# A change to a kernel

A Trainium2 kernel in raw Bass. Each change is traced through the code before it is run; then its result is given, and at the end why.

## The inputs

From the reference program:

~~~python
D_MODEL = 1024
BATCH = 1
SEQ = 256
DEPTH = 1
N_MEM = 256
EPS = 1e-6
FOX_HEADS = 8
FOX_HEAD_DIM = 64
FOX_WIDTH = FOX_HEADS * FOX_HEAD_DIM
Q_BLOCK = 128
GDN_HEADS = 4
GDN_HEAD_DIM = 128
GDN_WIDTH = GDN_HEADS * GDN_HEAD_DIM
CONV_WIDTH = 4
CHUNK = 64
MIX_WIDTH = FOX_WIDTH + GDN_WIDTH
IN_PROJ_SIZES = (FOX_WIDTH, FOX_WIDTH, FOX_WIDTH, FOX_HEADS,
                 GDN_WIDTH, GDN_WIDTH, GDN_WIDTH, GDN_WIDTH, GDN_HEADS, GDN_HEADS)
IN_PROJ_WIDTH = sum(IN_PROJ_SIZES)
SPLIT_POINTS = tuple(np.cumsum(IN_PROJ_SIZES)[:-1].tolist())
MEM_HEADS = 4
MEM_HEAD_DIM = D_MODEL // MEM_HEADS
D_FF = 2816
FFN_RESIDUAL_WEIGHT = 0.5
CONV_WIDTH_2 = D_MODEL
CONV_TAPS = 31
DIFF_HEADS = 8
DIFF_HEAD_DIM = 64
DIFF_V_DIM = 2 * DIFF_HEAD_DIM
QK_WIDTH = DIFF_HEADS * 2 * DIFF_HEAD_DIM
ATTN_WIDTH = DIFF_HEADS * DIFF_V_DIM
ROPE_THETA = 500000.0
ROPE_DIM = DIFF_HEAD_DIM // 4
IN_SIZES = (CONV_WIDTH_2, CONV_WIDTH_2, QK_WIDTH, QK_WIDTH, ATTN_WIDTH, D_MODEL, D_MODEL)
def setup_inputs(seed=0):
    out = dict(first_inputs(seed))
    for name, value in second_inputs(seed + 1).items():
        if name != "x":
            out[name + "_2"] = value
    return out
def setup_inputs(seed=0):
    import zlib
    import numpy as np
    out = dict(_drawn_inputs(seed))
    spreads = {}
    factors = {'ffn1_post_norm': 3.338,
     'gdn_out_norm': 3.304,
     'mix_post_norm': 2.901,
     'mem_pre_norm': 3.858,
     'mem_kv_norm': 2.733,
     'mem_post_norm': 3.343,
     'ffn2_pre_norm': 4.346,
     'ffn2_post_norm': 6.842,
     'norm1_g_2': 6.874,
     'conv_dw_b_2': 64.0,
     'conv_ln_g_2': 43.695,
     'conv_ln_b_2': 64.0,
     'b_pw2_2': 64.0,
     'q_norm_g_2': 8.0,
     'k_norm_g_2': 8.0,
     'lambda_q1_2': 64.0,
     'lambda_k1_2': 64.0,
     'lambda_q2_2': 8.0,
     'lambda_k2_2': 8.0,
     'subln_g_2': 39.775,
     'norm2_g_2': 6.784,
     'router_bias_2': 8.0}
    for name, (base, spread) in spreads.items():
        noise = np.random.default_rng([zlib.crc32(name.encode()), seed]).standard_normal(out[name].shape)
        drawn = base * np.exp(spread * noise) if base else spread * noise
        out[name] = __import__('jax').numpy.asarray(drawn.astype(out[name].dtype))
    for name, factor in factors.items():
        out[name] = (out[name] * factor).astype(out[name].dtype)
    return out
~~~

## The kernel

This version passes the check below. Parts that the changes do not touch are left out, as marked.

~~~python
from contextlib import ExitStack
import math
import numpy as np
import concourse.bass as bass
from concourse import mybir
F32 = mybir.dt.float32
F32R = mybir.dt.float32r
I32 = mybir.dt.int32
ALU = mybir.AluOpType
ACT = mybir.ActivationFunctionType
AX = mybir.AxisListType
P = 128
D = 1024
DC = D // P
S = 256
T = S // P
EPS = 1e-6
D_FF = 2816
FB = 256
NF = D_FF // FB
N_EXP = 64
NS = 4
SLOT = DC * 512 + 2 * D
LOADS = 3
PEEL = 2
STAGES = "ABCDEF"
NEG = -1e30
LEVELS = 6
ARENA = 16448
class Steps:
    def __init__(self, eng, own):
        self.eng, self.own, self.count = eng, own, {}
    def __call__(self, ins, sem=None):
        sem = self.own if sem is None else sem
        self.count[sem.name] = self.count.get(sem.name, 0) + 1
# ... lines 36 to 39 left out
        self.eng, self.full, self.free, self.n = eng, full, free, 0
    def fill(self):
        if self.n >= 8:
            self.eng.wait_ge(self.free, self.n - 7)
        self.n += 1
        return (self.n - 1) % 8
    def take(self):
        self.n += 1
        self.eng.wait_ge(self.full, self.n)
        return (self.n - 1) % 8
# ... lines 50 to 65 left out
def program(nc, A, out, ctx):
    sems = {}
    def sem(name):
        if name not in sems:
            sems[name] = ctx.enter_context(nc.semaphore(name))
        return sems[name]
    def sb(name, shape, dt=F32):
        return ctx.enter_context(nc.sbuf_tensor(name, shape, dt))
    ring = [sb(f"ring{i}", [P, SLOT]) for i in range(NS)]
    wide = [r[:, 0:DC * 512].rearrange("p (c n) -> p c n", c=DC) for r in ring]
    down = [r[:, DC * 512:SLOT].rearrange("p (f n) -> p f n", f=2) for r in ring]
    h = sb("h", [P, T, D])
    xn = sb("xn", [P, T, D])
    xT = sb("xT", [P, DC, S])
    ident = sb("ident", [P, P])
    tri1 = sb("tri1", [P, 2 * P])
    tri, ones = tri1[:, 0:P], tri1[:, P:2 * P]
# ... lines 83 to 91 left out
    sm = sb("sm", [P, 528])
    gainb = [sb(f"gainb{i}", [P, D]) for i in range(2)]
    preg = sb("preg", [P, 5, DC])
    arena = sb("arena", [P, ARENA])
    ps = [ctx.enter_context(nc.psum_tensor(f"bank{i}", [P, 512], F32)) for i in range(8)]
    hybrid_gates = nc.dram_tensor("hybrid_gates", [2, P, T, D], F32).ap()
    def view(t, start, shape):
        v = t[:, start:start + int(np.prod(shape))]
        names = "abcd"[:len(shape)]
        if len(shape) > 1:
            v = v.rearrange(f"p ({' '.join(names)}) -> p {' '.join(names)}",
                            **{k: s for k, s in zip(names, shape)})
        return v
    def carve(start, *shape):
        end = start + int(np.prod(shape))
        assert end <= ARENA, (start, shape)
        return view(arena, start, shape), end
    def every(ap, *shape):
        for _ in shape:
            ap = ap.unsqueeze(1)
        return ap.to_broadcast([ap.shape[0], *shape, ap.shape[-1]])
    def along(ap, n):
        ap = ap.unsqueeze(len(ap.shape))
        return ap.to_broadcast([*ap.shape[:-1], n])
    psum_full, psum_free = sem("psum_full"), sem("psum_free")
# ... lines 117 to 125 left out
    release = []
# ... lines 127 to 161 left out
        def pass_on(self, n):
            for _ in range(n):
                self.q.n += 1
                passed.append(((self.q.n - 1) % 8, self.q.n))
            self.do.count[psum_free.name] = self.do.count.get(psum_free.name, 0) + n
# ... lines 167 to 188 left out
        def take(self):
            b, full = passed[self.own]
            self.own += 1
            self.eng.wait_ge(psum_full, full)
            return b
# ... lines 194 to 224 left out
        part = {1.0: eps, 0.5: eps4}[weight]
# ... lines 226 to 332 left out
        for _ in range(2):
# ... lines 334 to 350 left out
        how = "(c p) n -> p c n" if natural else "(p c) n -> p c n"
        return weight(name).rearrange(how, c=DC)[:, :, lo:lo + n]
# ... lines 353 to 355 left out
        def load(self, parts):
            b = self.block
            self.block += 1
            if b >= NS:
                self.eng.wait_ge(*release[b - NS])
            pairs = parts(b % NS)
            assert len(pairs) == LOADS
            for dst, src in pairs:
                self.eng.dma_start(dst, src).then_inc(loaded[b % NS], 16)
# ... lines 365 to 393 left out
        return [sem(f"{tag}_{x}") for x in ("gu_full", "silu_set", "hidden_set", "down_done")]
# ... lines 395 to 420 left out
        gu_full, _, hidden_set, down_done = ff_sems(tag)
        _, low_set = ff_weight_sems(tag)
        assert pe.q.n % 8 == 4
        def second(a, j, first, last):
            b = a + NS * j
            pe.eng.wait_ge(hidden_set, 2 * b + 2)
            pe.eng.wait_ge(low_set[2], b + 1)
            for f in range(2):
                for t in range(T):
                    for i, (w, x) in enumerate(PAIRS):
                        for m in range(2):
                            ins = pe.eng.matmul(
                                ff_bank(t, m)[:], ff_h[x][:, a % 2, f, t * P:(t + 1) * P],
                                (last_down if last else ff_w[2])[w][:, f, m * 512:(m + 1) * 512],
                                start=first and f == 0 and i == 0,
                                stop=last and f == 1 and i == 2, skip_group_check=True)
            ins.then_inc(down_done, 1)
# ... lines 438 to 470 left out
        gu_full, silu_set, hidden_set, down_done = ff_sems(tag)
        high_set, _ = ff_weight_sems(tag)
# ... lines 473 to 494 left out
    def vec_ff(v, tag, n, base, gate_loaded=None):
        _, silu_set, hidden_set, down_done = ff_sems(tag)
# ... lines 497 to 534 left out
        base = []
# ... lines 536 to 584 left out
    STAGE_PARTS = {"A": dense("ffn1", 0, True), "D": dense("ffn2", 4, False)}
    FH, FD = 8, 64
    GH, GD, CH = 4, 128, 64
# ... lines 588 to 597 left out
    def mixer():
# ... lines 599 to 610 left out
        softT, _ = carve(0, 3 * FH, P)
# ... lines 612 to 652 left out
        def pe_part(pe):
# ... lines 654 to 771 left out
            for n in range(chunks):
# ... lines 773 to 797 left out
                ins.then_inc(psum_full, 1)
# ... lines 799 to 1052 left out
    def memory():
        MH, HC = 4, 2
# ... lines 1055 to 1072 left out
        def vec_squares(v):
            v.eng.wait_ge(loaded[mem_block[0] % NS], 16 * LOADS * (mem_block[0] // NS + 1))
# ... lines 1075 to 1101 left out
        def pe_part(pe):
# ... lines 1103 to 1113 left out
            for t in range(T):
                for hd in range(0, MH, 2):
# ... lines 1116 to 1121 left out
                    ins.then_inc(psum_full, 1)
            for t in range(T):
                pe.get()
                for hd in range(0, MH, 2):
# ... lines 1126 to 1131 left out
                    ins.then_inc(psum_full, 1)
            pe.get()
            for c in range(0, DC, 2):
# ... lines 1135 to 1140 left out
                ins.then_inc(psum_full, 1)
# ... lines 1142 to 1147 left out
            def take(dst, n):
                for c in range(0, DC, 2):
                    b = v.q.take()
                    do(e.tensor_copy(dst[:, c:c + 2, :], view(ps[b], 0, (2, S))), psum_free)
# ... lines 1152 to 1213 left out
    SHIFT1, SCALE1, GATE1, SHIFT2, SCALE2, GATE2 = range(6)
    parts_E = xT[:].rearrange("p (n k) s -> p n (k s)", n=4)
    group_heads = sb("group_heads", [P, 1])
    BIAS0 = ARENA - D
    bias_rows, _ = carve(BIAS0, D)
# ... lines 1219 to 1223 left out
    def pe_mod_parts(pe, which, halves=(0, 1)):
        for n in halves:
            w = wide[pe.slot()]
            b = pe.q.fill()
            for c in range(DC):
                k = c % GROUPS4
                rows = slice(32 * k, 32 * (k + 1))
                ins = pe.eng.matmul(ps[b][rows, :], cT[:, c:c + 1].to_broadcast([P, 32]),
                                    w[:, c, :], start=c < GROUPS4, stop=c >= DC - GROUPS4)
            ins.then_inc(psum_full, 1)
            pe.released()
    def pe_mod_sums(pe, which, parts, halves=(0, 1)):
        for n in halves:
# ... lines 1237 to 1240 left out
            pe.eng.matmul(ps[b][:], group_heads[:].to_broadcast([P, P]), parts[:, n, :],
                          start=False, stop=True).then_inc(psum_full, 1)
    def pe_mod(pe, which, parts, halves=(0, 1)):
        pe_mod_parts(pe, which, halves)
        pe_mod_sums(pe, which, parts, halves)
# ... lines 1246 to 1252 left out
    def vec_mod_parts(v, parts, halves=(0, 1)):
        for n in halves:
            b = v.q.take()
            v.do(v.eng.tensor_copy(parts[:, n, :], ps[b][:]), psum_free)
            v.feed()
# ... lines 1258 to 1265 left out
    def vec_ada_norm(v, scale, shift):
# ... lines 1267 to 1276 left out
        v.eng.sem_inc(gain_used, 1)
# ... lines 1278 to 1285 left out
    def vec_gated_product(v, bank, gate):
        for t in range(T):
            tiles = [bank(t, n) for n in range(2)]
            for n in range(2):
                at = slice(n * 512, (n + 1) * 512)
# ... lines 1291 to 1293 left out
    def hybrid():
        TAPS, MAPS, HD, HEADS = 31, 16, 64, 8
# ... lines 1296 to 1344 left out
        def pool_part(eng, g, gains_before):
# ... lines 1346 to 1350 left out
            eng.dma_start(bias_rows[6:7], A["b_pw2_2"]).then_inc(bias_loaded, 16)
# ... lines 1352 to 1354 left out
        def pe_part(pe):
            mm, tr = pe.eng.matmul, pe.eng.transpose
# ... lines 1357 to 1364 left out
            ins.then_inc(psum_full, 1)
# ... lines 1366 to 1373 left out
            for t in range(T):
                for c in range(0, DC, 4):
# ... lines 1376 to 1379 left out
                    ins.then_inc(psum_full, 1)
# ... lines 1381 to 1390 left out
            for t in range(T):
                kw = (t + 1) * P
                for maps in bank_heads(t, MAPS):
# ... lines 1394 to 1399 left out
                    ins.then_inc(psum_full, 1)
            for t in range(T):
                pe.get()
                blocks = [(hd, k) for hd in range(HEADS) for k in range(t + 1)]
                for i in range(0, len(blocks), 4):
# ... lines 1405 to 1408 left out
                    ins.then_inc(psum_full, 1)
                pe.get()
                for h0 in range(0, HEADS, 4):
# ... lines 1412 to 1417 left out
                    ins.then_inc(psum_full, 1)
# ... lines 1419 to 1423 left out
        def vec_part(v):
            e, do = v.eng, v.do
            tt, ts, cp, stt = e.tensor_tensor, e.tensor_scalar, e.tensor_copy, \
# ... lines 1427 to 1444 left out
            left = 2 * math.pi
            for bits in (2.0 ** -5, 2.0 ** -15, None):
                part = float(np.float32(left)) if bits is None else round(left / bits) * bits
# ... lines 1448 to 1450 left out
            top = float(np.nextafter(np.float32(math.pi), np.float32(0)))
# ... lines 1452 to 1485 left out
            for i in range(2):
                at = slice(i * T, (i + 1) * T)
# ... lines 1488 to 1589 left out
            e.sem_inc(arena_free, 1)
        def act_part(a):
# ... lines 1592 to 1601 left out
            for i in range(3):
                for n in range(2):
                    for t in range(T):
# ... lines 1605 to 1608 left out
                        f(dst, src, ACT.Copy).then_inc(psum_free, 1)
# ... lines 1610 to 1650 left out
        def sp_part(sp):
# ... lines 1652 to 1660 left out
        return (pe_part, vec_part, act_part, sp_part), pool_part
    if "E" in STAGES:
# ... lines 1663 to 1688 stand in the diff
            return parts_at(name, "arena", start, *shape), start + n
        e = 0
        tok_high, e = rounded("tokens_high", e, T, DC, P)
# ... lines 1692 to 1705 stand in the diff
        own, e = carve(e, 2, 2)
        sh_sg, e = carve(e, 2, S)
        sh_hid, e = carve(e, 2, S)
        router, e = carve(e, DC, N_EXP)
        gate2 = gainb[(len(gain_order)) % 2][:]
        scale2, e = carve(e, D)
        shift2, e = carve(e, D)
        gates, e = carve(e, T, N_EXP)
        scores, e = carve(e, T, N_EXP)
        choice, e = carve(e, T, N_EXP)
        left, e = carve(e, T, N_EXP)
        best, e = carve(e, T, GROUPS, 8)
        more, e = carve(e, T, GROUPS, GROUPS)
# ... lines 1719 to 1753 stand in the diff
        def pool_part(eng, g, load_bias):
            if not load_bias:
                eng.wait_ge(arena_free, 1)
            if load_bias:
# ... lines 1758 to 1760 left out
                eng.dma_start(bias_rows[6:7], A["b_pw2_2"]).then_inc(bias_loaded, 16)
# ... lines 1762 to 1765 left out
        def pe_part(pe):
            mm, tr, wait = pe.eng.matmul, pe.eng.transpose, pe.eng.wait_ge
# ... lines 1768 to 1773 left out
            for t in range(T):
                for c in range(DC):
                    ins = mm(ps[b][:, t * N_EXP:(t + 1) * N_EXP], xT[:, c, t * P:(t + 1) * P],
                             router[:, c, :], start=c == 0, stop=c == DC - 1)
# ... lines 1778 to 1794 stand in the diff
                        ins = mm(ps[2 * t + n][:], sh_hid[:, f, t * P:(t + 1) * P],
                                 down[s][:, f, n * 512:(n + 1) * 512], start=f == 0, stop=False,
                                 skip_group_check=True)
                return ins
            def pick(q, k):
                bank = ps[6 + k % 2]
                for n in range(2):
                    c = 2 * k + n
                    for t in range(T):
                        for x, part in enumerate((tok_high, tok_low)):
                            ins = mm(bank[:, n * 256:(n + 1) * 256], part[:, t, c, :],
                                     picks[q % 2][:, t].rearrange("p m s -> p (m s)"),
                                     start=t == 0 and x == 0, stop=t == T - 1 and x == 1)
# ... lines 1808 to 1819 stand in the diff
                wait(seated_set, i + 1)
                for t in range(T):
                    for n in range(2):
# ... lines 1823 to 1892 stand in the diff
                for j in range(2):
# ... lines 1894 to 1915 stand in the diff
            vec_ada_norm(v, scale2, shift2)
            vec_mod_parts(v, parts_F, (0,))
# ... lines 1918 to 1920 left out
            cp(gate2[:, 0:512], ps[b][:]).then_inc(psum_free, 1)
# ... lines 1922 to 1925 left out
            do(tt(tok_low[:], xn[:].rearrange("p t (q c) -> p t c q", c=DC),
                  tok_high[:].bitcast(F32), ALU.subtract), tokens_low_set)
            b = v.q.take()
# ... lines 1929 to 1934 stand in the diff
            do(ts(seat[:, 1, :, 0], seat[:, 0, :, 0], float(P), None, ALU.add))
            v.answer()
# ... lines 1937 to 1951 left out
            for t in range(T):
                by_group = choice[:, t].rearrange("p (g e) -> p g e", g=GROUPS)
                do(tt(by_group, by_group, along(rank[:, t], PER), ALU.add))
# ... lines 1955 to 2025 stand in the diff
                    do(tt(y_low[:, n, :], ps[6 + n][:], y_high[:, n, :].bitcast(F32),
                          ALU.subtract), y_low_set)
            wait(routed_done, 1)
            vec_gated_product(v, ff_bank, gate2)
        def act_part(a):
# ... lines 2031 to 2035 left out
               tokens_high_set)
# ... lines 2037 to 2042 stand in the diff
            def pack(n):
                q, k = n // 4, n % 4
                wait(pick_full, n + 1)
                do(f(packed[q % 2][:, 2 * k:2 * k + 2, :], view(ps[6 + k % 2], 0, (2, 256)),
# ... lines 2047 to 2057 stand in the diff
                    wait(y_full, 2 * i + n + 1)
                    do(f(y_high[:, n, :], ps[6 + n][:], ACT.Copy), y_high_set)
        def sp_part(sp):
# ... lines 2061 to 2063 left out
            wait = sp.eng.wait_ge
            gu = A["w_exp_gu_2"].rearrange("l e (p c) n -> (l e) p c n", c=DC)
            dn = A["w_exp_down_2"].rearrange("l e (f p) n -> (l e) p f n", p=P)
            sg_ = weight("w_sh_gu_2").rearrange("(p c) n -> p c n", c=DC)
# ... lines 2068 to 2113 stand in the diff
    def _(eng):
        pe = Pe(eng)
        eng.wait_ge(consts, 1)
        for i, (pe_part, _, _, _) in enumerate(stages):
# ... lines 2118 to 2122 left out
    def _(eng):
# ... lines 2124 to 2127 left out
        for i, (_, vec_part, _, _) in enumerate(stages):
# ... lines 2129 to 2133 left out
    def _(eng):
# ... lines 2135 to 2138 left out
        for i, (_, _, act_part, _) in enumerate(stages):
# ... lines 2140 to 2149 left out
    def _(eng):
        g = Steps(eng, g_step)
        def select(ap, pattern, base, mult, op, fill):
            g(eng.affine_select(out=ap, in_=ap, pattern=pattern, compare_op=op, fill=fill,
                                base=base, channel_multiplier=mult))
        half = slice(0, P // 2)
# ... lines 2156 to 2163 left out
        eng.sem_inc(consts, 1)
# ... lines 2165 to 2180 left out
        for k in range(LEVELS):
            w = 1 << k
            part = levels[:, k, :].rearrange("p (i c) -> p i c", c=2 * w)[:, :, w:2 * w]
# ... lines 2184 to 2191 stand in the diff
        for k, name in enumerate(gain_order):
            if k >= 2:
# ... lines 2194 to 2201 left out
    def _(eng):
        sp = Sp(eng)
        eng.dma_start(h[:], A["x"].rearrange("b (t p) d -> p (b t) d", p=P)).then_inc(x_loaded, 16)
        for _, _, _, sp_part in stages:
# ... lines 2206 to 2219 left out
~~~

## The check

Each version is built for the chip and then run in the instruction-level simulator with its race detector on. The run must end, and the outputs must be finite and agree with the reference within bounds. A version can fail by a data race, a semaphore race, a deadlock, NaN or inf, wrong values, a read of memory that it has not written, or a refusal by the build. The simulator fills memory that was never written with NaN and refuses most reads of bytes that still belong to an earlier tile.

## Change 1, to the kernel above

~~~diff
--- before.py
+++ after.py
@@ -1663,26 +1663,10 @@
         STAGE_PARTS["E"], pool_E = hybrid()
     def experts():
         GROUPS, PER, TOP_GROUPS, SCALE = 8, 8, 4, 2.5
-        SEATS, OVER, PAIRED = 64, 32, 2
-        COLS = N_EXP + OVER
-        NPAIR = COLS // 2
-        NQUAD = COLS // 4
-        AHEAD = 2
-        LATE = [(13 * x) % OVER for x in range(OVER)]
-        quads, one, two = [], 0, 0
-        for q in range(NQUAD):
-            late = 0 if q < AHEAD else \
-                (q - AHEAD + 1) * OVER // (NQUAD - AHEAD) - (q - AHEAD) * OVER // (NQUAD - AHEAD)
-            first = slice(0, 4, 2) if late == 2 else slice(0, 4 - late)
-            after = slice(1, 4, 2) if late == 2 else slice(4 - late, 4)
-            quads.append((one, 4 - late, first, N_EXP + two, late, after))
-            one, two = one + 4 - late, two + late
-        assert (one, two) == (N_EXP, OVER)
-        column = [0] * COLS
-        for q, (c0, n0, at0, c1, n1, at1) in enumerate(quads):
-            for c, n, at in ((c0, n0, at0), (c1, n1, at1)):
-                for k, m in enumerate(range(4)[at][:n]):
-                    column[4 * q + m] = c + k
+        SEATS, LANES, STEPS = 32, 4, 32
+        COLS = LANES * STEPS
+        NOCT = STEPS // 2
+        ROUND = 1.5 * 2 ** 23
         def rounded(name, start, *shape):
             n = int(np.prod(shape))
             assert start + n <= ARENA
@@ -1692,14 +1676,16 @@
         tok_low, e = rounded("tokens_low", e, T, DC, P)
         picks, seated, y_high = [None] * 2, [None] * 2, None
         for i in range(2):
-            picks[i], e = rounded(f"picks{i}", e, T, 4, SEATS)
+            picks[i], e = rounded(f"picks{i}", e, T, 2 * LANES, SEATS)
             seated[i], e = rounded(f"seated{i}", e, S)
+        tables0 = e
         y_high, e = rounded("y_high", e, 2, 512)
         y_low, e = rounded("y_low", e, 2, 512)
         sg, e = carve(e, 256)
         hid, e = carve(e, 256)
         hidT, e = carve(e, 2, P)
         turn, e = carve(e, T, COLS)
+        turn64, e = carve(e, T, N_EXP)
         seat, e = carve(e, T, COLS, 2)
         count1, e = carve(e, P)
         token1, e = carve(e, S)
@@ -1719,35 +1705,46 @@
         bias64, e = carve(e, N_EXP)
         parts_F, e = carve(e, 2, 512)
         assert e <= BIAS0
-        turnT = view(arena, BIAS0, (S,))
-        gatesT = view(arena, BIAS0 + S, (S,))
-        late_of = view(arena, BIAS0 + 2 * S, (OVER,))
-        before = view(arena, BIAS0 + 2 * S + OVER, (OVER,))
-        late_turn = view(arena, BIAS0 + 2 * S + 2 * OVER, (OVER,))
+        ties, x = carve(tables0, N_EXP)
+        order, x = carve(x, N_EXP)
+        number, x = carve(x, N_EXP + 2)
+        block, x = carve(x, 2, STEPS, LANES)
+        under, x = carve(x, 2, STEPS, LANES)
+        blocks, x = carve(x, 2, STEPS, LANES)
+        again, x = carve(x, STEPS, LANES)
+        offset, x = carve(x, STEPS, LANES)
+        turnT, x = carve(x, S)
+        gatesT, x = carve(x, S)
+        assert x <= tables0 + 2 * D
         gsum, rank, total = view(sm, 0, (T, GROUPS)), view(sm, 16, (T, GROUPS)), \
             view(sm, 32, (T,))
-        many, blocks, upto, since = (view(sm, 40 + 2 * i, (2,)) for i in range(4))
-        late_rows = view(sm, 48, (OVER,))
-        late_no = sb("late_block_numbers", [P, OVER])
-        live = sb("block_has_tokens", [1, COLS], I32)
-        late_expert = sb("late_block_expert", [1, OVER], I32)
+        upto, since, share, start = view(sm, 40, (4,)), view(sm, 44, (1,)), view(sm, 45, (1,)), \
+            view(sm, 46, (2,))
+        rows = view(sm, 64, (2 * COLS,))
+        expert_at = sb("block_expert", [1, COLS], I32)
+        fresh = sb("block_is_new", [1, COLS], I32)
         packed = [x[:].rearrange("p a b -> p (a b)").rearrange("p (c n) -> p c n", c=DC)
                   for x in (xn, xT)]
         router_loaded = sem("router_loaded")
         tokens_high_set, tokens_low_set = sem("tokens_high_set"), sem("tokens_low_set")
         shared_full, shared_silu = sem("shared_gu_full"), sem("shared_silu_set")
         shared_hid, shared_done = sem("shared_hidden_set"), sem("shared_down_done")
-        mask_set, rank_full = sem("expert_mask_set"), sem("expert_rank_full")
-        tables_set, tables_full = sem("late_tables_set"), sem("late_tables_full")
-        late_full, late_set, live_set = sem("late_full"), sem("late_set"), sem("live_set")
+        gate2_parts_set = sem("gate2_parts_set")
+        mask_set, counts_full, rank_full = sem("expert_mask_set"), sem("counts_full"), \
+            sem("expert_rank_full")
+        order_set, order_full = sem("expert_order_set"), sem("expert_order_full")
+        blocks_set, experts_full, experts_set = sem("blocks_set"), sem("block_experts_full"), \
+            sem("block_experts_set")
+        turns_set, gates_set, tables_full = sem("turns_set"), sem("gates_set"), sem("tables_full")
+        tables_set, seats_full = sem("tables_set"), sem("block_seats_full")
         picks_set, pick_full, packed_set = sem("picks_set"), sem("pick_full"), sem("packed_set")
         own_full, own_set, seated_set = sem("own_full"), sem("own_set"), sem("seated_set")
-        gu_full, silu_set, hid_set = sem("pair_gu_full"), sem("pair_silu_set"), sem("pair_hid_set")
-        hidT_full, hidT_set = sem("pair_hidT_full"), sem("pair_hidT_set")
-        y_full, y_high_set, y_low_set = sem("pair_y_full"), sem("y_high_set"), sem("y_low_set")
+        gu_half, gu_full = sem("step_gu_half"), sem("step_gu_full")
+        silu_set, hid_set = sem("step_silu_set"), sem("step_hid_set")
+        hidT_full, hidT_set = sem("step_hidT_full"), sem("step_hidT_set")
+        y_full, y_high_set, y_low_set = sem("step_y_full"), sem("y_high_set"), sem("y_low_set")
         routed_done = sem("routed_done")
-        gu_in = [sem(f"expert_gu_in{i}") for i in range(NS)]
-        down_in = [sem(f"expert_down_in{i}") for i in range(NS)]
+        first_in, second_in, down_in = (sem(f"expert_{x}_in") for x in ("first", "second", "down"))
         base = []
         def slot_of(k):
             return (base[0] + 1 + k) % NS
@@ -1778,17 +1775,23 @@
             mm(ps[b][:, 128:256], ones, tri, start=True, stop=True)
             ins = mm(ps[b][:, 256:258], tri, ones[:, 0:2], start=True, stop=True)
             ins.then_inc(psum_full, 1)
-            pe_mod(pe, GATE2, parts_F, (1,))
+            pe_mod_parts(pe, GATE2, (1,))
+            wait(gate2_parts_set, 1)
+            b = pe.q.fill()
+            mm(ps[b][:], ident[:, GATE2:GATE2 + 1].to_broadcast([P, P]), bias_rows[:, 512:D],
+               start=True, stop=False)
+            mm(ps[b][:], group_heads[:].to_broadcast([P, P]), parts_F[:, 1, :], start=False,
+               stop=True).then_inc(psum_full, 1)
             pe.q.emptied()
             base.append(pe.block)
             s = pe.slot()
-            for f in range(2):
-                for k in range(2):
-                    for c in range(DC):
-                        at = slice((2 * k + f) * P, (2 * k + f + 1) * P)
-                        ins = mm(ps[4 + f][:, k * S:(k + 1) * S], wide[s][:, c, at], xT[:, c, :],
-                                 start=c == 0, stop=c == DC - 1)
-                ins.then_inc(shared_full, 1)
+            def shared_gu(f, k):
+                for c in range(DC):
+                    at = slice((2 * k + f) * P, (2 * k + f + 1) * P)
+                    ins = mm(ps[4 + f][:, k * S:(k + 1) * S], wide[s][:, c, at], xT[:, c, :],
+                             start=c == 0, stop=c == DC - 1)
+                if k:
+                    ins.then_inc(shared_full, 1)
             def shared_down(t):
                 for f in range(2):
                     for n in range(2):
@@ -1808,12 +1811,10 @@
                 ins.then_inc(pick_full, 1)
             def owners(i):
                 for t in range(T):
-                    for g in range(2):
-                        r = slice(SEATS * g, SEATS * (g + 1))
-                        m = 2 * (i % 2) + g
-                        ins = mm(ps[4 + i % 2][r, 256:258],
-                                 picks[i // 2 % 2][:, t, m, :].bitcast(F32),
-                                 seat[:, t, column[2 * i + g], :], start=t == 0, stop=t == T - 1)
+                    for g in range(LANES):
+                        ins = mm(ps[4 + i % 2][SEATS * g:SEATS * (g + 1), 256:258],
+                                 picks[i // 2 % 2][:, t, LANES * (i % 2) + g, :].bitcast(F32),
+                                 seat[:, t, LANES * i + g, :], start=t == 0, stop=t == T - 1)
                 ins.then_inc(own_full, 1)
             def scatter(i):
                 wait(y_low_set, 2 * (i + 1))
@@ -1823,70 +1824,79 @@
                         for part in (y_high, y_low):
                             ins = mm(ps[2 * t + n][:], seated[i % 2][:, t * P:(t + 1) * P],
                                      part[:, n, :], start=False,
-                                     stop=i == NPAIR - 1 and part is y_low, skip_group_check=True)
+                                     stop=i == STEPS - 1 and part is y_low, skip_group_check=True)
                 return ins
+            few = slice(0, N_EXP)
+            shared_gu(0, 0)
             wait(mask_set, 1)
+            for t in range(T):
+                mm(ps[7][:, 128:192], ones, left[:, t], start=t == 0, stop=t == T - 1)
+            for t in range(T):
+                ins = mm(ps[7][few, 192:194], left[:, t], ones[:, 0:2], start=t == 0,
+                         stop=t == T - 1)
+            ins.then_inc(counts_full, 1)
             mm(ps[7][:, 0:64], tri, left[:, 0], start=True, stop=True)
             mm(ps[7][:, 64:128], tri, left[:, 1], start=True, stop=False)
-            mm(ps[7][:, 64:128], ones, left[:, 0], start=False, stop=True)
-            for t in range(T):
-                mm(ps[7][:, 128:192], ones, left[:, t], start=t == 0, stop=t == T - 1)
-            for t in range(T):
-                ins = mm(ps[7][0:N_EXP, 192:194], left[:, t], ones[:, 0:2], start=t == 0,
-                         stop=t == T - 1)
-            ins.then_inc(rank_full, 1)
+            mm(ps[7][:, 64:128], ones, left[:, 0], start=False, stop=True).then_inc(rank_full, 1)
+            wait(order_set, 1)
+            mm(ps[7][few, 200:202], order[few], number[few, N_EXP:N_EXP + 2], start=True, stop=True)
+            mm(ps[7][few, 202:204], ones[few, few], number[few, N_EXP:N_EXP + 2], start=True,
+               stop=True).then_inc(order_full, 1)
+            wait(turns_set, 1)
+            for t in range(T):
+                tr(ps[6][few, t * P:(t + 1) * P], turn64[:, t], ident[:])
+            wait(blocks_set, 1)
+            mm(ps[7][0:32, 256:512], seat[few, 0, 0, 0:1].to_broadcast([N_EXP, 32]),
+               blocks[few].rearrange("p a b c -> p (a b c)"), start=True, stop=True)\
+                .then_inc(experts_full, 1)
+            shared_gu(0, 1)
+            wait(gates_set, 1)
+            for t in range(T):
+                ins = tr(ps[6][few, S + t * P:S + (t + 1) * P], gates[:, t, :], ident[:])
+            ins.then_inc(tables_full, 1)
+            shared_gu(1, 0)
+            wait(tables_set, 1)
+            now, shift = (x.rearrange("p b c -> p (b c)") for x in (blocks[few, 0], offset[few]))
+            for t in range(T):
+                at = slice(t * P, (t + 1) * P)
+                mm(ps[6][:, at], turnT[few, at], now, start=True, stop=False)
+                mm(ps[6][:, at], ones[few], shift, start=False, stop=True)
+                ins = mm(ps[6][:, S + t * P:S + (t + 1) * P], gatesT[few, at], now, start=True,
+                         stop=True)
+            ins.then_inc(seats_full, 1)
+            shared_gu(1, 1)
             wait(shared_hid, 2)
             shared_down(0)
-            wait(tables_set, 1)
-            mm(ps[7][0:N_EXP, 200:202], tri[0:N_EXP, 0:N_EXP], blocks[0:N_EXP], start=True,
-               stop=True)
-            for t in range(T):
-                tr(ps[6][0:N_EXP, t * P:(t + 1) * P], turn[:, t, 0:N_EXP], ident[:])
-                ins = tr(ps[6][0:N_EXP, S + t * P:S + (t + 1) * P], gates[:, t, :], ident[:])
-            ins.then_inc(tables_full, 1)
             shared_down(1).then_inc(shared_done, 1)
             release.append((shared_done, 1))
-            pe.block += COLS
-            wait(tables_set, 2)
-            few = slice(0, N_EXP)
-            for t in range(T):
-                at = slice(256 + t * OVER, 256 + (t + 1) * OVER)
-                mm(ps[7][:, at], turnT[few, t * P:(t + 1) * P], late_of[few], start=True, stop=False)
-                mm(ps[7][:, at], ones[few], late_turn[few], start=False, stop=True)
-                at = slice(320 + t * OVER, 320 + (t + 1) * OVER)
-                mm(ps[7][:, at], gatesT[few, t * P:(t + 1) * P], late_of[few], start=True, stop=True)
-            mm(ps[7][0:32, 384:384 + OVER], seat[few, 0, 0, 0:1].to_broadcast([N_EXP, 32]), late_of[few],
-               start=True, stop=True).then_inc(late_full, 1)
             wait(tokens_high_set, 1)
             wait(tokens_low_set, 1)
             wait(picks_set, 1)
             owners(0)
             for k in range(4):
-                if k % 2:
-                    wait(late_set, 1)
                 if k >= 2:
                     wait(packed_set, k - 1)
                 pick(0, k)
-            for i in range(NPAIR):
+            lanes = [slot_of(g) for g in range(LANES)]
+            for i in range(STEPS):
                 q, half = i // 2, i % 2
-                slots = [slot_of(2 * i + g) for g in range(2)]
-                use = [(2 * i + g) // NS + 1 for g in range(2)]
-                for g in range(2):
-                    wait(gu_in[slots[g]], 32 * use[g])
+                more = q + 1 < NOCT
                 wait(packed_set, 4 * (q + 1))
                 wait(own_set, i + 1)
-                for c in range(DC):
-                    for g in range(2):
-                        at = half * P + g * SEATS
-                        ins = mm(ps[4 + half][SEATS * g:SEATS * (g + 1), :],
-                                 packed[q % 2][:, c, at:at + SEATS], wide[slots[g]][:, c, :],
-                                 start=c == 0, stop=c == DC - 1, skip_group_check=True)
-                ins.then_inc(gu_full, 1)
+                for part, arrived, read in ((0, first_in, gu_half), (4, second_in, gu_full)):
+                    wait(arrived, 16 * LANES * (i + 1))
+                    for c in range(part, part + 4):
+                        for g, s in enumerate(lanes):
+                            at = half * P + g * SEATS
+                            ins = mm(ps[4 + half][SEATS * g:SEATS * (g + 1), :],
+                                     packed[q % 2][:, c, at:at + SEATS], wide[s][:, c, :],
+                                     start=c == 0, stop=c == DC - 1, skip_group_check=True)
+                    ins.then_inc(read, 1)
                 if i:
                     scatter(i - 1)
-                if i + 1 < NPAIR:
+                if i + 1 < STEPS:
                     owners(i + 1)
-                if q + 1 < NQUAD:
+                if more:
                     wait(picks_set, q + 2)
                     pick(q + 1, 2 * half)
                 wait(hid_set, i + 1)
@@ -1894,22 +1904,21 @@
                     ins = tr(ps[4 + half][:, j * P:(j + 1) * P], hid[:, j * P:(j + 1) * P],
                              ident[:])
                 ins.then_inc(hidT_full, 1)
-                if q + 1 < NQUAD:
+                if more:
                     pick(q + 1, 2 * half + 1)
-                for g in range(2):
-                    wait(down_in[slots[g]], 16 * use[g])
+                wait(down_in, 16 * LANES * (i + 1))
                 wait(hidT_set, i + 1)
                 for n in range(2):
-                    if q + 1 < NQUAD:
+                    if more:
                         wait(packed_set, 4 * (q + 1) + 2 * half + n + 1)
                     for j in range(2):
-                        for g in range(2):
+                        for g, s in enumerate(lanes):
                             r = slice(SEATS * g, SEATS * (g + 1))
                             ins = mm(ps[6 + n][r, :], hidT[:, j, r],
-                                     down[slots[g]][:, j, n * 512:(n + 1) * 512],
+                                     down[s][:, j, n * 512:(n + 1) * 512],
                                      start=j == 0, stop=j == 1, skip_group_check=True)
                     ins.then_inc(y_full, 1)
-            scatter(NPAIR - 1).then_inc(routed_done, 1)
+            scatter(STEPS - 1).then_inc(routed_done, 1)
         def vec_part(v):
             e, do, wait = v.eng, v.do, v.eng.wait_ge
             tt, ts, cp = e.tensor_tensor, e.tensor_scalar, e.tensor_copy
@@ -1929,6 +1938,7 @@
             do(cp(left, view(ps[b], 0, (T, N_EXP))))
             do(cp(count1, ps[b][:, 128:256]))
             do(cp(seat[:, 0, :, 0], ps[b][:, 256:257].to_broadcast([P, COLS])), psum_free)
+            v.pass_on(2)
             v.ask()
             do(cp(token1[:, 0:P], count1))
             do(ts(token1[:, P:S], count1, float(P), None, ALU.add))
@@ -1955,71 +1965,81 @@
                 do(e.max(best[:, t, 0, :], choice[:, t]))
                 do(e.match_replace(left[:, t], best[:, t, 0, :], choice[:, t], 2 * NEG))
             do(tt(left, left, choice, ALU.not_equal), mask_set)
+            few = slice(0, N_EXP)
+            of = number[few, N_EXP:N_EXP + 1]
+            wait(counts_full, 1)
+            do(ts(number[few], ps[7][few, 128:194], 1.0 / SEATS, 0.5 - 0.5 / SEATS, ALU.mult,
+                  ALU.add))
+            do(ts(number[few], number[few], ROUND, None, ALU.add))
+            do(ts(number[few], number[few], -ROUND, None, ALU.add))
+            do(e.scalar_tensor_tensor(ties[few], number[few, 0:N_EXP], of, tri[few, few],
+                                      ALU.is_equal, ALU.mult))
+            do(e.scalar_tensor_tensor(order[few], number[few, 0:N_EXP], of, ties[few],
+                                      ALU.is_lt, ALU.add), order_set)
+            wait(rank_full, 1)
+            do(tt(turn64, view(ps[7], 0, (T, N_EXP)), left, ALU.mult), turns_set)
+            wait(order_full, 1)
+            do(cp(upto[few], ps[7][few, 200:204]))
+            do(ts(share[few], upto[few, 2:3], 1.0 / COLS, None, ALU.mult))
+            do(tt(since[few], upto[few, 0:1], of, ALU.subtract))
+            place = count1[few].rearrange("p (g s) -> p s g", g=LANES)
+            for x in range(2):
+                do(ts(start[few, x:x + 1], share[few], -1.0 - x, 0.5 / COLS - 0.5, ALU.mult,
+                      ALU.add))
+                do(ts(block[few, x], place, share[few], start[few, x:x + 1], ALU.mult, ALU.add))
+            do(ts(block[few], block[few], ROUND, None, ALU.add))
+            do(ts(block[few], block[few], -ROUND, None, ALU.add))
+            do(ts(under[few], block[few], upto[few, 0:1], None, ALU.is_lt))
+            do(e.scalar_tensor_tensor(blocks[few], block[few], since[few], under[few],
+                                      ALU.is_ge, ALU.mult), blocks_set)
             do(tt(gates, scores, left, ALU.mult))
             do(e.tensor_reduce(total, gates, AX.X, ALU.add))
             do(e.reciprocal(total, total))
             do(ts(total, total, SCALE, None, ALU.mult))
-            do(tt(gates, gates, along(total, N_EXP), ALU.mult))
-            do(cp(seat[:, :, 0:N_EXP, 1], gates))
-            vec_mod_parts(v, parts_F, (1,))
-            b = v.q.take()
-            do(cp(gate2[:, 512:D], ps[b][:]), psum_free)
-            for f in range(2):
-                wait(shared_silu, f + 1)
-                do(tt(sh_hid[:, f], sh_sg[:, f], ps[4 + f][:, S:2 * S], ALU.mult), shared_hid)
+            do(tt(gates, gates, along(total, N_EXP), ALU.mult), gates_set)
+            wait(experts_full, 1)
+            do(cp(rows[0:1], ps[7][0:1, 256:512]))
+            do(ts(expert_at[:], rows[0:1, 0:COLS], -1.0, 0.0, ALU.add, ALU.max))
+            do(tt(rows[0:1, 0:COLS], rows[0:1, 0:COLS], rows[0:1, COLS:2 * COLS], ALU.subtract))
+            do(ts(fresh[:], rows[0:1, 0:COLS], 0.0, None, ALU.not_equal), experts_set)
+            do(tt(again[few], block[few, 0], block[few, 1], ALU.is_equal))
+            do(ts(offset[few], block[few, 0], since[few], -float(SEATS), ALU.subtract, ALU.mult))
+            do(e.scalar_tensor_tensor(offset[few], again[few], -4.0 * S, offset[few],
+                                      ALU.mult, ALU.add))
+            do(tt(offset[few], offset[few], blocks[few, 0], ALU.mult))
+            wait(tables_full, 1)
+            do(cp(turnT[few], ps[6][few, 0:S]))
+            do(cp(gatesT[few], ps[6][few, S:2 * S]), tables_set)
             def choose(q):
-                c0, n0, at0, c1, n1, at1 = quads[q]
+                at = slice(2 * LANES * q, 2 * LANES * (q + 1))
                 for t in range(T):
-                    for c, n, at in ((c0, n0, at0), (c1, n1, at1)):
-                        if n:
-                            last = t == T - 1 and (c == c1 or not n1)
-                            do(tt(picks[q % 2][:, t, at, :], every(count1[:, 0:SEATS], n),
-                                  along(turn[:, t, c:c + n], SEATS), ALU.is_equal),
-                               picks_set if last else None)
+                    do(tt(picks[q % 2][:, t], every(count1[:, 0:SEATS], 2 * LANES),
+                          along(turn[:, t, at], SEATS), ALU.is_equal),
+                       picks_set if t == T - 1 else None)
             def seats(i):
                 wait(own_full, i + 1)
                 do(cp(own[:, i % 2], ps[4 + i % 2][:, 256:258]), own_set)
                 do(ts(seated[i % 2][:], token1, own[:, i % 2, 0:1], None, ALU.is_equal),
                    seated_set)
-            wait(rank_full, 1)
-            do(tt(turn[:, :, 0:N_EXP], view(ps[7], 0, (T, N_EXP)), left, ALU.mult))
-            do(ts(live[:, 0:N_EXP], ps[7][0:1, 128:192], 0.5, None, ALU.is_gt), live_set)
-            few = slice(0, N_EXP)
-            do(cp(many[few], ps[7][few, 192:194]))
-            do(ts(blocks[few], many[few], SEATS + 0.5, None, ALU.is_gt))
-            for k in (2, 3):
-                do(e.scalar_tensor_tensor(blocks[few], many[few], k * SEATS + 0.5, blocks[few],
-                                          ALU.is_gt, ALU.add), tables_set if k == 3 else None)
+            wait(seats_full, 1)
+            do(cp(turn, view(ps[6], 0, (T, COLS))))
+            do(cp(seat[:, :, :, 1], view(ps[6], S, (T, COLS))))
             choose(0)
-            wait(tables_full, 1)
-            do(cp(upto[few], ps[7][few, 200:202]))
-            do(tt(since[few], upto[few], blocks[few], ALU.subtract))
-            do(ts(late_of[few], late_no[few], upto[few, 0:1], None, ALU.is_lt))
-            do(ts(before[few], late_no[few], since[few, 0:1], None, ALU.is_lt))
-            do(tt(late_of[few], late_of[few], before[few], ALU.subtract))
-            do(ts(late_turn[few], late_no[few], since[few, 0:1], 1.0, ALU.subtract, ALU.add))
-            do(ts(late_turn[few], late_turn[few], -float(SEATS), None, ALU.mult))
-            do(tt(late_turn[few], late_turn[few], late_of[few], ALU.mult))
-            do(cp(turnT[few], ps[6][few, 0:S]))
-            do(cp(gatesT[few], ps[6][few, S:2 * S]), tables_set)
+            for f in range(2):
+                wait(shared_silu, f + 1)
+                do(tt(sh_hid[:, f], sh_sg[:, f], ps[4 + f][:, S:2 * S], ALU.mult), shared_hid)
             choose(1)
-            wait(late_full, 1)
-            do(cp(turn[:, :, N_EXP:COLS], view(ps[7], 256, (T, OVER))))
-            do(cp(seat[:, :, N_EXP:COLS, 1], view(ps[7], 320, (T, OVER))))
-            do(cp(late_rows[0:1], ps[7][0:1, 384:384 + OVER]))
-            do(ts(live[:, N_EXP:COLS], late_rows[0:1], 0.5, None, ALU.is_gt))
-            do(ts(late_expert[:], late_rows[0:1], -1.0, 0.0, ALU.add, ALU.max), late_set)
             seats(0)
-            for i in range(NPAIR):
+            for i in range(STEPS):
                 half = i % 2
                 wait(silu_set, i + 1)
                 do(e.scalar_tensor_tensor(hid, ps[4 + half][:, 256:512], own[:, half, 1:2], sg,
                                           ALU.mult, ALU.mult), hid_set)
                 wait(hidT_full, i + 1)
                 do(cp(hidT, view(ps[4 + half], 0, (2, P))), hidT_set)
-                if i + 1 < NPAIR:
+                if i + 1 < STEPS:
                     seats(i + 1)
-                if half and i // 2 + 2 < NQUAD:
+                if half and i // 2 + 2 < NOCT:
                     choose(i // 2 + 2)
                 for n in range(2):
                     wait(y_high_set, 2 * i + n + 1)
@@ -2037,6 +2057,9 @@
             a.get()
             do(f(scores, left, ACT.Sigmoid))
             a.put()
+            f(parts_F[:, 1, :], ps[a.take()][:], ACT.Copy).then_inc(psum_free, 1)
+            a.eng.sem_inc(gate2_parts_set, 1)
+            f(gate2[:, 512:D], ps[a.take()][:], ACT.Copy).then_inc(psum_free, 1)
             for k in range(2):
                 wait(shared_full, k + 1)
                 do(f(sh_sg[:, k], ps[4 + k][:, 0:S], ACT.Silu), shared_silu)
@@ -2047,11 +2070,11 @@
                      ACT.Copy), packed_set)
             for k in range(4):
                 pack(k)
-            for i in range(NPAIR):
+            for i in range(STEPS):
                 half = i % 2
                 wait(gu_full, i + 1)
                 do(f(sg, ps[4 + half][:, 0:256], ACT.Silu), silu_set)
-                if i // 2 + 1 < NQUAD:
+                if i // 2 + 1 < NOCT:
                     for k in range(2):
                         pack(4 * (i // 2 + 1) + 2 * half + k)
                 for n in range(2):
@@ -2068,46 +2091,40 @@
             sd = weight("w_sh_down_2").rearrange("(f p) n -> p f n", p=P)
             sp.load(lambda s: [(wide[s][:, 0:4, :], sg_[:, 0:4, :]),
                                (wide[s][:, 4:8, :], sg_[:, 4:8, :]), (down[s], sd)])
-            def expert(c):
-                if c < N_EXP:
-                    return c
-                x = c - N_EXP
-                return sp.eng.value_load(late_expert[0:1, x:x + 1], min_val=0, max_val=N_EXP - 1)
-            for i in range(NPAIR):
-                here = [(k, column[k], slot_of(k)) for k in (2 * i, 2 * i + 1)]
-                if i == AHEAD:
-                    wait(live_set, 1)
-                if i == 2 * AHEAD:
-                    wait(late_set, 1)
-                if i < AHEAD:
-                    for k, c, s in here:
-                        wait(*release[base[0] + 1 + k - NS])
-                        for a in (0, 4):
-                            sp.eng.dma_start(wide[s][:, a:a + 4, :], gu[c][:, a:a + 4, :])\
-                              .then_inc(gu_in[s], 16)
-                        sp.eng.dma_start(down[s], dn[c]).then_inc(down_in[s], 16)
-                    continue
-                which = [(expert(c), sp.eng.value_load(live[0:1, c:c + 1], min_val=0, max_val=1))
-                         for _, c, _ in here]
-                wait(gu_full, i - 1)
-                for (k, c, s), (x, some) in zip(here, which):
-                    for a in (0, 4):
-                        sp.eng.dma_start(wide[s][:, a:a + 4, :].unsqueeze(1),
-                                         gu[bass.ds(x, 1), :, a:a + 4, :].rearrange(
-                                             "e p c n -> p e c n"), cond=some)\
-                          .then_inc(gu_in[s], 16)
-                wait(y_full, 2 * (i - 1))
-                for (k, c, s), (x, some) in zip(here, which):
-                    sp.eng.dma_start(down[s].unsqueeze(1),
-                                     dn[bass.ds(x, 1)].rearrange("e p f n -> p e f n"),
-                                     cond=some).then_inc(down_in[s], 16)
-            sp.block += COLS
-        def late_numbers(eng, g):
-            for x, number in enumerate(LATE):
-                g(eng.memset(late_no[:, x:x + 1], float(number)))
-        return (pe_part, vec_part, act_part, sp_part), pool_part, late_numbers
+            def number_at(x, top):
+                return sp.eng.value_load(x, min_val=0, max_val=top)
+            def first(g, x, **how):
+                half(g, x, 0, first_in, **how)
+            def second(g, x, **how):
+                half(g, x, 4, second_in, **how)
+            def half(g, x, a, arrived, **how):
+                sp.eng.dma_start(wide[slot_of(g)][:, a:a + 4, :].unsqueeze(1),
+                                 gu[bass.ds(x, 1), :, a:a + 4, :].rearrange("e p c n -> p e c n"),
+                                 **how).then_inc(arrived, 16)
+            def last(g, x, **how):
+                sp.eng.dma_start(down[slot_of(g)].unsqueeze(1),
+                                 dn[bass.ds(x, 1)].rearrange("e p f n -> p e f n"),
+                                 **how).then_inc(down_in, 16)
+            wait(experts_set, 1)
+            here = [number_at(expert_at[0:1, g:g + 1], N_EXP - 1) for g in range(LANES)]
+            for g, x in enumerate(here):
+                wait(*release[base[0] + 1 + g - NS])
+                first(g, x)
+                second(g, x)
+            for g, x in enumerate(here):
+                last(g, x)
+            for i in range(1, STEPS):
+                here = [(number_at(expert_at[0:1, c:c + 1], N_EXP - 1),
+                         number_at(fresh[0:1, c:c + 1], 1))
+                        for c in range(LANES * i, LANES * (i + 1))]
+                for read, count, load in ((gu_half, i, first), (gu_full, i, second),
+                                          (y_full, 2 * i, last)):
+                    wait(read, count)
+                    for g, (x, new) in enumerate(here):
+                        load(g, x, cond=new)
+        return (pe_part, vec_part, act_part, sp_part), pool_part
     if "F" in STAGES:
-        STAGE_PARTS["F"], pool_F, late_numbers = experts()
+        STAGE_PARTS["F"], pool_F = experts()
     stages = [STAGE_PARTS[x] for x in STAGES]
     block = ctx.enter_context(nc.Block())
     @block.tensor
@@ -2184,8 +2201,6 @@
             g(eng.memset(part, 1.0))
             select(part, [[-2 * w, P // (2 * w)], [0, w]], 0, 1, ALU.is_ge, 0.0)
             select(part, [[2 * w, P // (2 * w)], [0, w]], w, -1, ALU.is_gt, 0.0)
-        if "F" in STAGES:
-            late_numbers(eng, g)
         eng.sem_inc(consts, 1)
         for dst, src in params[PRE_GAINS:]:
             eng.dma_start(dst, src, allow_slow_non_contiguous=True).then_inc(params_loaded, 16)
~~~

### Trace

1. The diff in order.
 - Constants: 64 seats and 96 columns become 32 seats, 4 lanes, 32 steps and 128 columns. The compile-time late-block tables go.
 - Arena: `picks` becomes `T, 8, 32`; `turn` and `seat` widen; `turn64` is added; new tables overlay `y_high` and `y_low` at `tables0`; small scalars move in `sm`.
 - Semaphores: `counts_full`, `order_*`, `blocks_set`, `experts_*`, `turns_set`, `gates_set`, `seats_full`, `gate2_parts_set`, `gu_half`, and three shared DMA semaphores.
 - PE: the GATE2 half is split around `gate2_parts_set`. The `shared_gu` matmuls of the shared expert go to banks 4 and 5 in four pieces, interleaved with table matmuls in banks 6 and 7. Four lanes run per step.
 - Vector: sorts experts by block count, makes the tables and passes two banks to ACT.
 - ACT: evacuates those two banks.
 - SP: loads per lane, with `cond` from step 1 on.
 - Pool: `late_numbers` goes.

2. Space. `picks` keeps 2·8·32 = 512 words. The overlay takes 64+64+66+3·256+2·128+2·256 = 1730 words, below 2048. From `tok_high` through `parts_F` the printed carves reach about 15172, and `BIAS0` is 15424; a few carves are left out, so the exact total is not formed. `rows` ends at 64+256 = 320 of `sm`'s 528. No fault is shown.

3. Can 128 columns hold all blocks? 256 tokens choose 8 experts each, 2048 choices. The sum of ceilings is at most (2048 + 64·31)/32 = 126. Rounding: count 0 gives 0.484→0, 1 gives 0.516→1, 32 gives 1.484→1, 33 gives 1.516→2. These are correct ceilings.

4. Placement. `place` at (s,g) is 32g+s+1. The expression rounds (c−1)·total/128 + 1/256 − 0.5, which is the floor and never a tie. The total lies between 64 and 126, so `share` is below 1 and no block is skipped. For c=1 the previous block rounds to −1, hence new. A repeated block gets offset −1024, which matches no seat. `fresh` compares experts with the previous place, which is the same lane's previous step except at s=0, where the load is unconditional. The values close.

5. DMA counts. Step i waits for `first_in` at 64(i+1): 64, 1088 at i=16, 2048 at i=31. Step i's loads are issued only after `gu_half` ≥ i, and that increment follows the PE's wait for the previous 64. Two rounds never mix. `gu_full` ≥ i and `y_full` ≥ 2i guard the other halves alike. Lane 3's slot is the shared expert's, guarded by `shared_done`. No deadlock follows: `experts_set` needs only `blocks_set` and one bank-7 matmul ahead of it on the PE.

6. Output rows 0, 32, 64 and 96 are legal tile starts. Each lane has its own quadrant, so its `start` clears only its own bits.

7. Bank 7 at the counts. The PE issues the counts into `ps[7][:, 128:192]` and `ps[7][few, 192:194]`, then `ins.then_inc(counts_full, 1)`, and directly afterwards `mm(ps[7][:, 0:64], tri, left[:, 0], ...)` and two matmuls to columns 64:128. Vector does `wait(counts_full, 1)` and reads `ps[7][few, 128:194]`. Is there a wait between that read and the three matmuls? The PE's next wait is `wait(order_set, 1)`, after them. The columns are disjoint, but the Trainium skill's PSUM page states that a TensorE write and a VectorE read in one bank × quadrant at the same time collide whatever the columns, with wrong data for the reader. Partitions 0–63 are shared by both. Nothing orders the pair.

8. Bank 7 again. Vector's last `order` instruction raises `order_set`, then it waits `rank_full` and reads `view(ps[7], 0, (T, N_EXP))` for `turn64`. On `order_set` the PE writes `ps[7][few, 200:204]`. `turns_set` is awaited only after those two matmuls. The same bank and quadrants 0 and 1 are again touched unordered. The removed code issued all count and rank matmuls before a single `rank_full`, and wrote bank 7 next only after `wait(tables_set, 1)`, which followed Vector's reads.

9. Later bank uses. The `ps[7][0:32, 256:512]` matmul follows `blocks_set`, after the `upto` read. Bank 6 is refilled after `tables_set`; `pick(0, 0)` follows `picks_set`, after the `turn` and `seat` copies. Bank 4's `owners(0)` follows `shared_hid` 2. These close.

10. `gate2_parts_set`. ACT issues `f(parts_F[:, 1, :], ...).then_inc(psum_free, 1)`, outside `do`, then a separate `a.eng.sem_inc(gate2_parts_set, 1)`. The PE reads `parts_F[:, 1, :]` after that semaphore. Is the copy finished by then? The PSUM page says an increment on a trailing sequencer instruction is no completion signal; only one attached to the engine instruction, or on a drain, is. No wait for the copy stands between the two printed lines. `pe.q.fill()` waits for a count of n−7, which need not include this release. How the builder lowers `sem_inc` is not shown, so this is a second, less sure, unordered write and read.

11. Weighing. Layout, arithmetic, lane loads and the semaphore chain hold. Step 10 is met earlier in the program but depends on how `sem_inc` is lowered. Steps 7 and 8 follow from printed lines: Vector is released to read bank 7 exactly when the PE goes on writing it. The forecast is a data race reported on a PSUM bank conflict, or on `parts_F` just before it, both of the same kind.

Verdict before the run: it fails with a data race (chance of passing: 25 in 100).

### Result

The version failed with a data race.

~~~text
RaceCondition: Single-core race (core 0)
READ(arena) without proper synchronization with prior op WRITE(arena) which is Activation instruction #325, but this READ is only synchronized with Activation instructions through #324.
Prior Instruction I-11079 : ACT Activation wait:S[psum_full]>=275 out=[dt.float32@arena_set+14660:[[16448, 128], [1, 512]]] in=[dt.float32@bank2_set:[[512, 128], [1, 512]], 0, 1, 0] func=ActivationFunctionType.Copy  update:S[psum_free]++1
Current Instruction I-3980 :  PE Matmult out=[dt.float32@bank3_set:[[512, 128], [1, 512]]] in=[dt.float32@arena_set+14660:[[16448, 128], [1, 512]], dt.float32@group_heads_set:[[1, 128], [0, 128]]] start_tensor_calc=False stop_tensor_calc=True tile_size=(128, 128) tile_position=(0, 0)  update:S[psum_full]++1
~~~

## Trying a fix

Step 10 found this fault: Activation instruction #325 is the `parts_F[:, 1, :]` copy at arena+14660, I-3980 the PE matmul reading it, and `sem_inc` covers only through #324. The copy's `psum_free` increment must order it. Bank 7's unordered pairs, steps 7 and 8, are mended too.

~~~diff
--- before.py
+++ after.py
@@ -1730,5 +1730,4 @@
         shared_full, shared_silu = sem("shared_gu_full"), sem("shared_silu_set")
         shared_hid, shared_done = sem("shared_hidden_set"), sem("shared_down_done")
-        gate2_parts_set = sem("gate2_parts_set")
         mask_set, counts_full, rank_full = sem("expert_mask_set"), sem("counts_full"), \
             sem("expert_rank_full")
@@ -1777,5 +1776,5 @@
             ins.then_inc(psum_full, 1)
             pe_mod_parts(pe, GATE2, (1,))
-            wait(gate2_parts_set, 1)
+            wait(psum_free, pe.q.n)
             b = pe.q.fill()
             mm(ps[b][:], ident[:, GATE2:GATE2 + 1].to_broadcast([P, P]), bias_rows[:, 512:D],
@@ -1830,4 +1829,7 @@
             shared_gu(0, 0)
             wait(mask_set, 1)
+            mm(ps[7][:, 0:64], tri, left[:, 0], start=True, stop=True)
+            mm(ps[7][:, 64:128], tri, left[:, 1], start=True, stop=False)
+            mm(ps[7][:, 64:128], ones, left[:, 0], start=False, stop=True).then_inc(rank_full, 1)
             for t in range(T):
                 mm(ps[7][:, 128:192], ones, left[:, t], start=t == 0, stop=t == T - 1)
@@ -1836,12 +1838,9 @@
                          stop=t == T - 1)
             ins.then_inc(counts_full, 1)
-            mm(ps[7][:, 0:64], tri, left[:, 0], start=True, stop=True)
-            mm(ps[7][:, 64:128], tri, left[:, 1], start=True, stop=False)
-            mm(ps[7][:, 64:128], ones, left[:, 0], start=False, stop=True).then_inc(rank_full, 1)
             wait(order_set, 1)
+            wait(turns_set, 1)
             mm(ps[7][few, 200:202], order[few], number[few, N_EXP:N_EXP + 2], start=True, stop=True)
             mm(ps[7][few, 202:204], ones[few, few], number[few, N_EXP:N_EXP + 2], start=True,
                stop=True).then_inc(order_full, 1)
-            wait(turns_set, 1)
             for t in range(T):
                 tr(ps[6][few, t * P:(t + 1) * P], turn64[:, t], ident[:])
@@ -2059,5 +2058,4 @@
             a.put()
             f(parts_F[:, 1, :], ps[a.take()][:], ACT.Copy).then_inc(psum_free, 1)
-            a.eng.sem_inc(gate2_parts_set, 1)
             f(gate2[:, 512:D], ps[a.take()][:], ACT.Copy).then_inc(psum_free, 1)
             for k in range(2):
~~~

`fill()` implies one `psum_free` increment per filled bank, so a count of `pe.q.n` includes the ACT copy's own. Every earlier release is independent of later PE work, so no deadlock is expected. In bank 7, `turns_set` needs only `rank_full`, now raised before `counts_full`, so that wait closes too. The risk is a count kept differently in left-out lines, or a later fault in the lane loads or left-out carves that this race hid. Chance of passing: 66 in 100.

The patched version passed the check.

The run confirms the `parts_F` cure and that the count `pe.q.n` is reached; the patched version was not run on a chip. "must order it" is too strong: an increment on a drain placed after the copy could order it too. `turns_set` does not need only `rank_full`: on Vector it also stands behind `wait(counts_full, 1)`, which the PE raises before either wait, so no deadlock follows. The try also names left-out carves, but every carve of the experts stage's arena is printed. The wait also asks for every earlier bank's release. The bank 7 reordering gives up starting the rounding before the rank matmuls and the order matmuls beside the `turn64` read. No run tested it alone.

## Why change 1 failed

The rule is in the Trainium skill's PSUM page: an increment attached to an engine instruction fires at its completion, and one on a trailing sequencer instruction does not. The release count helps only when it is waited for in full; `fill()` asks for `self.n - 7`. By that page a chip could read stale `parts_F` and give a wrong `gate2`. No chip run shows it.

In the first kernel Vector copied this half through `v.do` in `vec_mod_parts`, and the PE summed it through `pe_mod`, likely after a wait in the left-out lines of `pe_mod_sums`.

The trace in hindsight. The forecast of the trace was right in kind. Step 10 decided it, though step 11 put it behind the bank 7 conflicts as dependent on lowering; the message settles that doubt for the checker.

The message's offset confirms step 2's end of `parts_F`: 14660 + 512 = 15172. Its clause that a few carves are left out is false: all of them are printed, from `tok_high` to `parts_F`, and they add up to exactly 15172.

The bank 7 conflicts of steps 7 and 8 follow from the printed lines, but the failing run stopped elsewhere, so no run shows them. The patched version has neither: no bank 7 matmul follows the counts until `wait(order_set, 1)` and `wait(turns_set, 1)` are both past.

To carry over. When an evacuation moves to another engine and its result gets a new semaphore, check that this semaphore's increment includes the write's completion (raised by the writing instruction, by a drain after it or behind that engine's own wait for the write, for instance), or that the reader waits on another count that includes it. A following `sem_inc` alone is not enough. When one batch of matmuls is split by an early signal, check whether the released reader shares a PSUM bank and quadrant with the matmuls that follow.
